# A change to a kernel

A Trainium2 kernel in Tile. Each change is traced through the code before it is run; then its result is given, and at the end why.

## The inputs

From the reference program:

~~~python
D_MODEL = 1024
BATCH = 1
SEQ = 512
DEPTH = 1
CHUNK = 64
Q_BLOCK = 128
EPS = 1e-6
FOX_HEADS = 4
FOX_DIM = 128
GDN_HEADS = 4
GDN_DK = 128
GDN_DV = 128
GDN_CONV = 4
SB_HEADS = 4
SB_DIM = 128
MEM_TOKENS = 256
MEM_HEADS = 4
MEM_DIM = 128
D_FF = 2816
FFN_CONV = 3
N_BRANCH = 3
FOX_W = FOX_HEADS * FOX_DIM
GDN_KW = GDN_HEADS * GDN_DK
GDN_VW = GDN_HEADS * GDN_DV
SB_W = SB_HEADS * SB_DIM
MEM_W = MEM_HEADS * MEM_DIM
IN_SPLITS = (
    FOX_W, FOX_W, FOX_W, FOX_HEADS,
    GDN_KW, GDN_KW, GDN_VW, GDN_HEADS, GDN_HEADS, GDN_VW,
    SB_W, SB_W, SB_W,
    N_BRANCH * D_MODEL,
)
N_IN = sum(IN_SPLITS)
kernel_name = "hybrid_fox_gdn_stickbreak_encoder"
~~~

The reference program's inputs, by name, type and shape:

~~~text
x: float32 [1, 512, 1024]
mem: float32 [1, 256, 1024]
norm_mix: float32 [1, 1024]
w_in: float32 [1, 1024, 8204]
fox_fbias: float32 [1, 4]
fox_qnorm: float32 [1, 128]
fox_knorm: float32 [1, 128]
gdn_conv: float32 [1, 4, 1536]
gdn_a_log: float32 [1, 4]
gdn_dt_bias: float32 [1, 4]
gdn_onorm: float32 [1, 128]
gate_bias: float32 [1, 3072]
w_oa: float32 [1, 512, 1024]
w_ob: float32 [1, 512, 1024]
w_oc: float32 [1, 512, 1024]
w_out: float32 [1, 1024, 1024]
norm_xq: float32 [1, 1024]
norm_mem: float32 [1, 1024]
w_mq: float32 [1, 1024, 512]
w_mkv: float32 [1, 1024, 1024]
mq_norm: float32 [1, 128]
mk_norm: float32 [1, 128]
w_mo: float32 [1, 512, 1024]
norm_ffn: float32 [1, 1024]
w_up: float32 [1, 1024, 5632]
ffn_conv: float32 [1, 3, 5632]
ffn_conv_b: float32 [1, 5632]
w_down: float32 [1, 2816, 1024]
~~~

## The kernel

This version passes the check below.

~~~python
import math
from contextlib import ExitStack
import numpy as np
import concourse.bass as bass
import concourse.tile as tile
from concourse import mybir
F32 = mybir.dt.float32
F32R = mybir.dt.float32r
BF16 = mybir.dt.bfloat16
AF = mybir.ActivationFunctionType
ALU = mybir.AluOpType
AX = mybir.AxisListType
P = 128
DB, MB, GB = 3, 3, 2
WB = (3, 2, 2)
DEFERRED = ("gk", "gq")
CROSS = "k0 q0 k1 q1 w0 k2 q2 w1 k3 q3 w2 w3 v"
ORDER = """K Q N V q R k v p0 F0 p1 F1 f0 S0 p2 S1 F2 p3 f1 e s0 S2 F3 z l f2 n0 n1 S3 n2 n3 n4 n5 f3 s1 s2
s3 n6 a0 a1 n7 c0 y0 y1 y2 y3 c1 b0 b1"""
D = 1024
T = 512
KC = D // P
M = 256
DFF = 2816
NF = DFF // P
H = 4
C = 64
EPS = 1e-6
NEG = -1e30
SCALE = P ** -0.5
COLS = {}
_n = 0
for _name, _w in (("norm_mix", 8), ("norm_mem", 8), ("norm_xq", 8), ("norm_ffn", 8),
                  ("fox_q", 1), ("fox_k", 1), ("mq", 1), ("mk", 1), ("onorm", 1),
                  ("gate_bias", 24), ("gdn_conv", 48), ("ffn_conv", 132), ("ffn_conv_b", 44),
                  ("row_bias", 1), ("row_alog", 1), ("row_sign", 1), ("eps", 1)):
    COLS[_name] = _n
    _n += _w
NCOLS = _n
CONST = {}
_n = 0
for _name, _w in (("ident", P), ("tri", P), ("mask_t", P), ("blk", 4), ("blk_low", 4), ("blk_up", 4)):
    CONST[_name] = (_n, _w)
    _n += _w
NCONST = _n
UNITS = {}
_n = 0
for _name, _w in (("gk", 4), ("gq", 4), ("rows", 1), ("gv", 4), ("f", 12), ("s", 12), ("gate0", 8), ("woa", 4),
                  ("gate2", 8), ("woc", 4), ("gz", 4), ("gate1", 8), ("wob", 4),
                  ("wout", 8), ("mq", 4), ("mk", 4), ("mv", 4), ("mo", 4), ("up", 44), ("down", 22)):
    UNITS[_name] = _n
    _n += _w
NUNITS = _n
def build(nc, tc, ctx, x_t, mem_t, w, cols_d, const_d, unit_d, out_t, dbg=None):
    cp = ctx.enter_context(tc.tile_pool(name="cp", bufs=1))
    wp = ctx.enter_context(tc.tile_pool(name="wp", bufs=3))
    sp = ctx.enter_context(tc.tile_pool(name="sp", bufs=2))
    pd = ctx.enter_context(tc.tile_pool(name="pd", bufs=DB, space=bass.MemoryType.PSUM))
    pm = ctx.enter_context(tc.tile_pool(name="pm", bufs=MB, space=bass.MemoryType.PSUM))
    pg = ctx.enter_context(tc.tile_pool(name="pg", bufs=GB, space=bass.MemoryType.PSUM))
    V, S, G, PE = nc.vector, nc.scalar, nc.gpsimd, nc.tensor
    pool = {}
    def tiles_of(which, tag, bufs, shape=(T,)):
        def alloc(name, dt=F32, n=None):
            return pool[which].tile([P, *(shape if n is None else (n,))], dt, tag=tag, name=name, bufs=bufs)
        return alloc
    work = tiles_of("work", "n", 4)
    awork = tiles_of("work", "w", 8)
    vwork = tiles_of("work", "v", 2)
    gwork = tiles_of("gdn", "gw", 7)
    gkeep = tiles_of("gdn", "gk", 18)
    atile = tiles_of("attn", "a", 16)
    hquad = tiles_of("h", "h", 4, (4, T))
    xquad = tiles_of("late", "xr", 2, (4, T))
    ztile = tiles_of("cross", "z", 18)
    nwork = tiles_of("cross", "zn", 12)
    zquad = tiles_of("cross", "zq", 4, (4, T))
    hidden = tiles_of("hidden", "hid", 2 * NF)
    ptile = tiles_of("pair", "p", 13)
    def dense_ps(name):
        return pd.tile([P, T], F32, tag="d", name=name)
    def misc_ps(name):
        return pm.tile([P, T], F32, tag="m", name=name)
    def gdn_ps(name):
        return pg.tile([P, T], F32, tag="g", name=name)
    def dump(name, ap):
        if dbg is not None and name in dbg:
            nc.sync.dma_start(dbg[name], ap)
    def exp_ln_tables():
        tc.keep_in_program_order(S.preload_act_table_set("natural_log_exp_and_others"))
    def in_one_go(after, tiles, func):
        with tc.issue_after(after.ins), tc.high_priority():
            for t in tiles:
                S.activation(t, t, func)
            exp_ln_tables()
    cols = cp.tile([P, NCOLS], F32, tag="cols", name="cols")
    const = cp.tile([P, NCONST], F32, tag="const", name="const")
    def col(name, i=0, lo=0, hi=P):
        return cols[lo:hi, COLS[name] + i:COLS[name] + i + 1]
    def cst(name):
        o, n = CONST[name]
        return const[:, o:o + n]
    eps = col("eps")
    gains = cols[:, COLS["fox_q"]:COLS["onorm"] + 1]
    ident = cst("ident")
    ones = cp.tile([P, P], F32, tag="ones", name="ones")
    ones_r = cp.tile([P, P], F32R, tag="ones_r", name="ones_r")
    units = {}
    def load_unit(u):
        raw = wp.tile([P, 1024], F32, tag="wraw", name=f"wraw{u}", bufs=WB[0])
        nc.sync.dma_start(raw, w[u])
        return raw
    def split_unit(u):
        raw = units.pop(u) if u in units else load_unit(u)
        hi = wp.tile([P, 1024], F32R, tag="whi", name=f"whi{u}", bufs=WB[1])
        lo = wp.tile([P, 1024], F32R, tag="wlo", name=f"wlo{u}", bufs=WB[2])
        S.activation(hi, raw, AF.Copy)
        V.tensor_tensor(lo, raw, hi.bitcast(F32), ALU.subtract)
        return hi, lo
    def split(src, alloc, name):
        hi = alloc(name + "h", F32R)
        lo = alloc(name + "l", F32R)
        S.activation(hi, src, AF.Copy)
        V.tensor_tensor(lo, src, hi.bitcast(F32), ALU.subtract)
        return hi, lo
    def split_scaled(src, hi, lo, g):
        S.activation(hi, src, AF.Copy, scale=g)
        V.scalar_tensor_tensor(lo, src, g, hi.bitcast(F32), ALU.mult, ALU.subtract)
        return hi, lo
    def mm3(ps, unit, blocks, xs, first, last):
        hi, lo = unit
        for i, (b, (xh, xl)) in enumerate(zip(blocks, xs)):
            PE.matmul(ps, hi[:, b], xh, start=first and i == 0, stop=False)
            PE.matmul(ps, hi[:, b], xl, start=False, stop=False)
        for i, (b, (xh, _)) in enumerate(zip(blocks, xs)):
            PE.matmul(ps, lo[:, b], xh, start=False, stop=last and i == len(xs) - 1)
    def block(i, n=P):
        return slice(i * P, i * P + n)
    def project(u, xs, name, n=T):
        ps = dense_ps(name)
        mm3(ps[:, :n], split_unit(u), [block(k) for k in range(KC)], xs, True, True)
        return ps
    def project_tokens(u, xs, name, nt):
        ps = [dense_ps(f"{name}{t}") for t in range(nt)]
        for g in range(4):
            hi, lo = split_unit(u + g)
            for t in range(nt):
                for q in range(2):
                    kc = 2 * g + q
                    s = slice(q * T, q * T + T)
                    b = slice(t * P, t * P + P)
                    xh, xl = xs[kc][0][:, b], xs[kc][1][:, b]
                    PE.matmul(ps[t], xh, hi[:, s], start=kc == 0, stop=False)
                    PE.matmul(ps[t], xh, lo[:, s], start=False, stop=False)
                    PE.matmul(ps[t], xl, hi[:, s], start=False, stop=kc == KC - 1)
        return ps
    def project_heads(u, ys, name, n=4):
        for g in range(n):
            unit = split_unit(u + g)
            for q in range(2):
                ps = dense_ps(f"{name}{2 * g + q}")
                mm3(ps, unit, [block(4 * q + k) for k in range(4)], ys, True, True)
                yield 2 * g + q, ps
    def rsqrt(ps, name, scale, n=T, work=work):
        a = work(name + "a", F32, n)
        b = work(name + "b", F32, n)
        S.activation(a, ps, AF.Ln, bias=eps, scale=scale)
        S.activation(a, a, AF.Exp, scale=-0.5)
        S.activation(b, a, AF.Square, scale=math.sqrt(scale))
        V.scalar_tensor_tensor(b, ps, EPS / scale, b, ALU.add, ALU.mult)
        V.scalar_tensor_tensor(a, b, -3.0, a, ALU.add, ALU.mult)
        return a
    def head_norm(src, name, scale, n=T, work=work, psum=misc_ps, light=False):
        sq = work(name + "s", F32, n)
        S.activation(sq, src, AF.Square)
        ps = psum(name + "p")
        if light:
            PE.matmul(ps[:, :n], ones, sq, start=True, stop=True)
        else:
            hi, lo = split(sq, lambda name, dt: work(name, dt, n), name)
            PE.matmul(ps[:, :n], ones_r, hi, start=True, stop=False)
            PE.matmul(ps[:, :n], ones_r, lo, start=False, stop=True)
        return rsqrt(ps[:, :n], name, scale, n, work)
    def sum_squares(tiles, name, eng, n=T):
        acc = work(name + "0", F32, n)
        S.activation(acc, tiles[0], AF.Square)
        for i, t in enumerate(tiles[1:]):
            sq = work(f"{name}{i + 1}", F32, n)
            S.activation(sq, t, AF.Square)
            eng.tensor_tensor(acc, acc, sq, ALU.add)
        return acc
    def load_mem(name, alloc):
        out = []
        for k in range(4):
            t = alloc(f"{name}{k}")
            nc.sync.dma_start(t, mem_t[:, k])
            out += [t[:, :M], t[:, M:]]
        return out
    def split_mem(tiles, name, alloc):
        out = []
        for k in range(0, KC, 2):
            hi = alloc(f"{name}h{k}", F32R)
            lo = alloc(f"{name}l{k}", F32R)
            for q in range(2):
                s = slice(q * M, q * M + M)
                out.append(split_scaled(tiles[k + q], hi[:, s], lo[:, s], col("norm_mem", k + q)))
        return out
    def open_pool(name, stack):
        pool[name] = stack.enter_context(tc.tile_pool(name=name, bufs=1))
    open_pool("h", ctx)
    open_pool("work", ctx)
    mixing = ExitStack()
    open_pool("attn", mixing)
    open_pool("pair", mixing)
    gdn_stage = ExitStack()
    open_pool("gdn", gdn_stage)
    nc.sync.dma_start(cols, cols_d)
    hs = []
    for k in range(KC):
        t = ptile(f"x{k}")
        nc.sync.dma_start(t, x_t[:, k])
        hs.append(t)
        if k in (0, 2, 5):
            u = UNITS["gk"] + len(units)
            units[u] = load_unit(u)
    nc.sync.dma_start(const, const_d)
    exp_ln_tables()
    V.tensor_scalar(gains, gains, -0.5, None, ALU.mult)
    G.memset(ones, 1.0)
    V.tensor_copy(ones_r, ones)
    xs, acc = [], None
    for k in range(KC):
        sq = work(f"xsq{k}")
        S.activation(sq, hs[k], AF.Square)
        xs.append(split_scaled(hs[k], gkeep(f"xh{k}", F32R), gkeep(f"xl{k}", F32R), col("norm_mix", k)))
        if acc is not None:
            V.tensor_tensor(sq, sq, acc, ALU.add)
        acc = sq
    ps = misc_ps("xps")
    PE.matmul(ps, ones, acc, start=True, stop=True)
    r_x = cp.tile([P, T], F32, tag="rh", name="r_x")
    V.tensor_scalar(r_x, rsqrt(ps, "rx", 1.0 / D), -0.5, None, ALU.mult)
    gl = cp.tile([P, H, 8], F32, tag="gl", name="gl")
    egl = cp.tile([P, H, 8], F32, tag="egl", name="egl")
    ident_b = cp.tile([P, P], BF16, tag="identb", name="identb")
    V.tensor_copy(ident_b, ident)
    mkt = cp.tile([P, P], BF16, tag="mkt", name="mkt")
    V.tensor_copy(mkt, cst("mask_t"))
    mkt2 = mkt[:, None, :].to_broadcast([P, 4, P])
    def v4(t):
        return t.rearrange("p (a b) -> p a b", a=4)
    def normalize():
        for k in range(KC):
            if k % 4 == 0:
                two = hquad(f"hh{k // 4}", F32R), hquad(f"hl{k // 4}", F32R)
            hi, lo = two[0][:, k % 4], two[1][:, k % 4]
            t = hs[k]
            V.scalar_tensor_tensor(t, t, col("norm_mix", k), r_x, ALU.mult, ALU.mult)
            S.activation(hi, t, AF.Copy)
            V.tensor_tensor(lo, t, hi.bitcast(F32), ALU.subtract)
            hs[k] = hi, lo
    conv = {}
    raws = {}
    def project_conv(g):
        raws[g] = []
        for h in range(H):
            u = UNITS[g] + h
            t = atile(f"{g}u{h}")
            if g in DEFERRED:
                V.tensor_tensor(t, project(u, xs, f"{g}{h}"), r_x, ALU.mult)
            else:
                S.activation(t, project(u, hs, f"{g}{h}"), AF.Copy)
            raws[g].append(t)
    def convolve(g, base):
        conv[g] = cs = [ptile(f"{g}{h}") for h in range(H)]
        for h in range(H):
            t, c, w = raws[g][h], conv[g][h], 4 * (base + h)
            last = S.activation(c, t, AF.Copy, scale=col("gdn_conv", w + 3))
            for i in (1, 2, 3):
                V.scalar_tensor_tensor(c[:, i:], t[:, :T - i], col("gdn_conv", w + 3 - i), c[:, i:], ALU.mult, ALU.add)
        in_one_go(last, cs, AF.Silu)
    R = 96
    rh = rl = None
    rc = cp.tile([P, 4, 3, H], F32, tag="rcol", name="rcol")
    ngc = cp.tile([P, 4, H], F32, tag="ngc", name="ngc")
    beta = cp.tile([P, 4, H], F32, tag="beta", name="beta")
    bege = cp.tile([P, 4, H], F32, tag="bege", name="bege")
    tail = cp.tile([P, 4, H], F32, tag="tail", name="tail")
    def scalars():
        nonlocal rh, rl
        ps = dense_ps("rows")
        mm3(ps[:R, :], split_unit(UNITS["rows"]), [block(k, R) for k in range(KC)], hs, True, True)
        u1 = work("rows_u")
        u2 = work("rows_e")
        msk = work("rows_m")
        ncoef = cp.tile([P, 1], F32, tag="ncoef", name="ncoef")
        G.memset(msk[0:32], 1.0)
        G.memset(msk[32:64], 0.0)
        G.memset(msk[64:96], 1.0)
        G.memset(msk[64:96, 0::C], 0.0)
        V.tensor_scalar(u1[:R], ps[:R, :], col("row_bias", 0, 0, R), col("row_sign", 0, 0, R), ALU.add, ALU.mult)
        S.activation(u2[:R], u1[:R], AF.Abs)
        S.activation(u2[:R], u2[:R], AF.Exp, scale=-1.0)
        S.activation(u2[:R], u2[:R], AF.Ln, bias=1.0)
        V.scalar_tensor_tensor(u1[:R], u1[:R], 0.0, u2[:R], ALU.max, ALU.add)
        S.activation(ncoef[:R], col("row_alog", 0, 0, R), AF.Exp)
        V.tensor_scalar(u1[:R], u1[:R], ncoef[:R], -1.0, ALU.mult, ALU.mult)
        rows = work("rows")
        V.tensor_tensor_scan(rows[:R], msk[:R], u1[:R], 0.0, ALU.mult, ALU.add)
        dump("rows", rows[:R])
        rh = cp.tile([P, T], F32R, tag="rh", name="rh")
        rl = cp.tile([P, T], F32R, tag="rl", name="rl")
        S.activation(rh[:R], rows[:R], AF.Copy)
        V.tensor_tensor(rl[:R], rows[:R], rh[:R].bitcast(F32), ALU.subtract)
        ps = misc_ps("rcol")
        for t in range(4):
            PE.transpose(ps[:, t * R:t * R + R], rows[:R, t * P:t * P + P], ident[:R, :R])
        V.tensor_copy(rc, ps[:, :4 * R].rearrange("p (a b c) -> p a b c", a=4, b=3)[:, :, :, :H])
        V.tensor_scalar(ngc, rc[:, :, 2], -1.0, None, ALU.mult)
        S.activation(beta, rc[:, :, 1], AF.Exp)
        V.tensor_tensor(bege, rc[:, :, 1], rc[:, :, 2], ALU.add)
        S.activation(bege, bege, AF.Exp)
    def select(ps, kind, h, stop=True):
        sel = sp.tile([P, P], F32R, tag="sel", name=f"sel_{kind}{h}")
        def unit(r):
            return ident[:R, r:r + 1].to_broadcast([R, P])
        if kind == "-c":
            V.tensor_scalar(sel[:R], unit(h), -1.0, None, ALU.mult)
        else:
            V.tensor_copy(sel[:R], unit(64 + h))
        PE.matmul(ps, sel[:R], rh[:R], start=True, stop=False)
        PE.matmul(ps, sel[:R], rl[:R], start=False, stop=stop)
    def blocks(name):
        return gwork(name).rearrange("p (a b) -> p a b", a=16)
    comp = blocks("comp")
    comp_low = blocks("comp_low")
    G.memset(comp_low, 0.0)
    atts = [gkeep(f"att{i}") for i in range(2)]
    prep = []
    def prep_head(h):
        cq, ck, cv = (conv[g][h] for g in ("gq", "gk", "gv"))
        rk = head_norm(ck, f"gkn{h}", 1.0, work=gwork, psum=gdn_ps, light=True)
        V.scalar_tensor_tensor(ck, ck, -0.5, rk, ALU.mult, ALU.mult)
        rq = head_norm(cq, f"gqn{h}", 1.0, work=gwork, psum=gdn_ps, light=True)
        V.scalar_tensor_tensor(cq, cq, -0.5 * SCALE, rq, ALU.mult, ALU.mult)
        q, k = cq, ck
        pt = gdn_ps(f"pt{h}")
        select(pt, "g", h)
        qg = gkeep(f"qg{h}")
        S.activation(qg, pt, AF.Exp)
        V.tensor_copy(gl[:, h, :], pt[:, C - 1::C])
        PE.matmul(v4(pt), ident_b, mkt2, start=False, stop=True, skip_group_check=True)
        et = gwork(f"et{h}")
        for t in range(4):
            s = slice(t * P, t * P + P)
            S.activation(et[:, s], pt[:, s], AF.Exp, bias=ngc[:, t, h:h + 1])
        S.activation(egl[:, h, :], gl[:, h, :], AF.Exp)
        for f in range(2):
            b = slice(f * C, f * C + C)
            V.tensor_tensor(tail[b, :, h], gl[b, h, f::2], rc[b, :, 2, h], ALU.subtract)
        S.activation(tail[:, :, h], tail[:, :, h], AF.Exp)
        pk = gdn_ps(f"pk{h}")
        pq = gdn_ps(f"pq{h}")
        for t in range(4):
            s = slice(t * P, t * P + P)
            PE.matmul(pk[:, s], k[:, s], k[:, s], start=True, stop=True)
            PE.matmul(pq[:, s], k[:, s], q[:, s], start=True, stop=True)
        hh = slice(4 * h, 4 * h + 4)
        for m in range(4):
            b = slice(m * 32, m * 32 + 32)
            V.tensor_tensor(comp[b, hh, :], v4(pk)[b, :, b], v4(et)[b, :, b], ALU.mult)
            if m % 2 == 0:
                c = slice(m * 32 + 32, m * 32 + 64)
                V.tensor_tensor(comp_low[b, hh, :], v4(pk)[b, :, c], v4(et)[b, :, c], ALU.mult)
        att = atts[h // 2][:, h % 2 * 256:h % 2 * 256 + 256].rearrange("p (a b) -> p a b", a=4)
        for f in range(2):
            b = slice(f * C, f * C + C)
            V.tensor_tensor(att[b], v4(pq)[b, :, b], v4(et)[b, :, b], ALU.mult)
        pkt = gdn_ps(f"pkt{h}")
        pvt = gdn_ps(f"pvt{h}")
        kb = gkeep(f"kb{h}")
        kt = gkeep(f"kt{h}")
        vb = gkeep(f"vb{h}")
        for t in range(4):
            s = slice(t * P, t * P + P)
            PE.transpose(pkt[:, s], k[:, s], ident)
            PE.transpose(pvt[:, s], cv[:, s], ident)
        for dst, src, c in ((kb, pkt, bege), (kt, pkt, tail), (vb, pvt, beta)):
            V.tensor_tensor(v4(dst), v4(src), c[:, :, h:h + 1].to_broadcast([P, 4, P]), ALU.mult)
        V.tensor_tensor(qg, q, qg, ALU.mult)
        prep.append((kb, kt, vb, qg, att))
    inverse = []
    bup = cp.tile([P, 4, H, 4], F32, tag="bup", name="bup")
    def eliminate():
        low = [ptile(f"low{f}").rearrange("p (j i) -> p j i", j=32) for f in range(2)]
        inv = gwork("inv")
        nc.scalar.dma_start(inv, unit_d)
        inv = inv.rearrange("p (i c) -> p i c", i=32)
        for f in range(2):
            s = slice(16 * f, 16 * f + 16)
            V.transpose(low[f].rearrange("p j i -> p i j"),
                        comp[:, :, None, s].to_broadcast([P, 16, 2, 16]).rearrange("p h c i -> p i h c"))
        bl = cp.tile([P, 32], F32, tag="bl", name="bl")
        V.transpose(bl, beta.rearrange("p t h -> p h t")[:, :, :, None].to_broadcast([P, H, 4, 2]))
        for f in range(2):
            V.tensor_tensor(low[f], low[f], bl[:, None, 16 * f:16 * f + 16].to_broadcast([P, 32, 16]), ALU.mult)
        V.tensor_tensor(bup, beta[:, :, :, None].to_broadcast([P, 4, H, 4]),
                        cst("blk_up")[:, None, None, :].to_broadcast([P, 4, H, 4]), ALU.mult)
        for j in range(31):
            n, m = 31 - j, j // 2 + 1
            t = gwork(f"tmp{j}")[:, :n * m].rearrange("p (a b) -> p a b", a=n)
            for f in range(2):
                a, b = max(j + 1, 16 * f), 16 * f + 16
                if a < b:
                    V.tensor_tensor(t[:, a - j - 1:b - j - 1], low[f][:, j, a - 16 * f:, None].to_broadcast([P, b - a, m]),
                                    inv[:, j, None, :m].to_broadcast([P, b - a, m]), ALU.mult)
            V.tensor_tensor(inv[:, j + 1:, :m], inv[:, j + 1:, :m], t, ALU.subtract)
        xcomp = blocks("xcomp")
        ycomp = blocks("ycomp")
        inverse[:] = xcomp, ycomp
        V.transpose(xcomp.rearrange("p h (c e) -> p c h e", e=2), inv.rearrange("p i c -> p c i"))
        V.transpose(ycomp, xcomp)
    def expand(dst, src, blk, h):
        G.tensor_tensor(dst.rearrange("p (t m c) -> p t m c", t=4, m=4),
                        src[:, 4 * h:4 * h + 4, None, :].to_broadcast([P, 4, 4, 32]),
                        cst(blk)[:, None, :, None].to_broadcast([P, 4, 4, 32]), ALU.mult)
    gdn = []
    def last_level():
        xcomp, ycomp = inverse
        bts, ys = [], []
        for h in range(H):
            bts.append(gwork(f"bt{h}"))
            expand(bts[h], comp_low, "blk_low", h)
        ps = gdn_ps("t1p")
        for h in range(H):
            for t in range(4):
                o = (4 * h + t) * 32
                PE.matmul(ps[:, o:o + 32], bts[h][:, t * P:t * P + P], xcomp[:, 4 * h + t], start=True, stop=True)
        for h in range(H):
            ys.append(gwork(f"y{h}"))
            expand(ys[h], ycomp, "blk", h)
            V.tensor_tensor(bts[h].rearrange("p (t m c) -> p t m c", t=4, m=4),
                            ps[:, h * P:h * P + P].rearrange("p (t c) -> p t c", t=4)[:, :, None, :].to_broadcast([P, 4, 4, 32]),
                            bup[:, :, h, :, None].to_broadcast([P, 4, 4, 32]), ALU.mult)
        ps = gdn_ps("yp")
        for h in range(H):
            for t in range(4):
                o = (4 * h + t) * 32
                PE.matmul(ps[:, o:o + 32], bts[h][:, t * P:t * P + P], ycomp[:, 4 * h + t], start=True, stop=True)
        for h in range(H):
            for m in (0, 2):
                b = slice(m * 32, m * 32 + 32)
                S.activation(v4(ys[h])[b, :, m * 32 + 32:m * 32 + 64],
                             ps[b, h * P:h * P + P].rearrange("p (t c) -> p t c", t=4), AF.Copy, scale=-1.0)
        for h in range(H):
            kb, kt, vb, qg, att = prep[h]
            y = ys[h]
            dump(f"y{h}", y)
            pu = gdn_ps(f"pu{h}")
            pw = gdn_ps(f"pw{h}")
            for t in range(4):
                s = slice(t * P, t * P + P)
                PE.matmul(pu[:, s], y[:, s], vb[:, s], start=True, stop=True)
                PE.matmul(pw[:, s], kb[:, s], y[:, s], start=True, stop=True)
            S.activation(vb, pu, AF.Copy)
            S.activation(kb, pw, AF.Copy)
            gdn.append((vb, kb, qg, att, kt))
    st = [None] * H
    def scan(n):
        t, f = divmod(n, 2)
        b = slice(f * C, f * C + C)
        s = slice(t * P, t * P + P)
        cc = slice(n * C, n * C + C)
        sts = gwork(f"st{n}")
        vns = gwork(f"vn{n}")
        for h in range(H):
            u, wt, qg, att, kt = gdn[h]
            ps = gdn_ps(f"sc{n}{h}")
            if n:
                vn = vns[:, h * P:h * P + P]
                PE.matmul(ps[b, :P], wt[:, cc], st[h], start=True, stop=True)
                V.tensor_tensor(vn[b], u[b, s], ps[b, :P], ALU.subtract)
                vnb = vn[b]
                PE.matmul(ps[:, 256:256 + C], st[h], qg[:, cc], start=True, stop=False)
            else:
                vnb = u[b, s]
            PE.matmul(ps[:, 256:256 + C], vnb, att[b, t], start=n == 0, stop=True)
            S.activation(qg[:, cc], ps[:, 256:256 + C], AF.Copy)
            if n < 7:
                PE.matmul(ps[:, P:2 * P], kt[b, s], vnb, start=True, stop=True)
                s2 = sts[:, h * P:h * P + P]
                if n:
                    V.scalar_tensor_tensor(s2, st[h], egl[:, h, n:n + 1], ps[:, P:2 * P], ALU.mult, ALU.add)
                else:
                    V.tensor_copy(s2, ps[:, P:2 * P])
                st[h] = s2
    def qkv_head(u, h, name, norm, alloc):
        out = alloc(h)
        for which in range(2):
            ps = project(u + 3 * h + which, hs, f"{name}{which}{h}")
            t = out[which]
            if norm is None:
                S.activation(t, ps, AF.Copy, scale=1.0 if which else SCALE)
            else:
                S.activation(t, ps, AF.Copy)
                r = head_norm(t, f"{name}n{which}{h}", 1.0 / P)
                V.scalar_tensor_tensor(t, t, col(norm[which]), r, ALU.mult, ALU.mult)
        ps = project(u + 3 * h + 2, hs, f"{name}v{h}")
        t = vwork(f"{name}vt{h}")
        S.activation(t, ps, AF.Copy)
        ps = misc_ps(f"{name}vp{h}")
        for j in range(4):
            s = slice(j * P, j * P + P)
            PE.transpose(ps[:, s], t[:, s], ident)
        S.activation(out[2], ps, AF.Copy)
        return out
    def packed(name, kinds):
        out, half = [], None
        for i, dt in enumerate(kinds):
            a, c = awork(f"{name}{i}0", dt), awork(f"{name}{i}2", dt)
            if half is None or half[0] != dt:
                t = awork(f"{name}{i}1", dt)
                b, half = t[:, :256], (dt, t[:, 256:])
            else:
                b, half = half[1], None
            out.append([a[:, 384:], b, a[:, :384], c])
        return out
    ya = []
    fox = [None] * H
    def fox_head(h):
        fq, fk, fv = fox[h]
        pc = misc_ps(f"fc{h}")
        select(pc, "-c", h)
        dms, pts = packed(f"fd{h}", (F32, F32))
        for i, dm in enumerate(dms):
            S.activation(dm, pc[:, :P * (i + 1)], AF.Identity, bias=rc[:, i, 0, h:h + 1])
            G.affine_select(dm[:, i * P:], dm[:, i * P:], [[-1, P]], ALU.is_ge, NEG, base=0, channel_multiplier=1)
        out = misc_ps(f"fo{h}")
        for i, dm in enumerate(dms):
            n = P * (i + 1)
            q = slice(i * P, i * P + P)
            ps = misc_ps(f"fs{h}{i}")
            PE.matmul(ps[:, :n], fq[:, q], fk[:, :n], start=True, stop=True)
            V.scalar_tensor_tensor(dm, ps[:, :n], SCALE, dm, ALU.mult, ALU.add)
            mx = sp.tile([P, 2], F32, tag="mx", name=f"fm{h}{i}", bufs=4)
            V.tensor_reduce(mx[:, 0:1], dm, AX.X, ALU.max, negate=True)
            S.activation(dm, dm, AF.Exp, bias=mx[:, 0:1], accum_out=mx[:, 1:2])
            V.reciprocal(mx[:, 1:2], mx[:, 1:2])
            V.tensor_scalar(dm, dm, mx[:, 1:2], None, ALU.mult)
            ps = misc_ps(f"fT{h}{i}")
            for j in range(i + 1):
                s = slice(j * P, j * P + P)
                PE.transpose(ps[:, s], dm[:, s], ident)
            pt = pts[i]
            if i % 2:
                S.activation(pt, ps[:, :n], AF.Copy)
            else:
                V.tensor_copy(pt, ps[:, :n])
            for j in range(i + 1):
                PE.matmul(out[:, q], fv[:, j * P:j * P + P], pt[:, j * P:j * P + P], start=j == 0, stop=j == i)
        ya.append(split(out, atile, f"ya{h}"))
    def fox_tiles(h):
        return [atile(f"f{i}{h}") for i in range(3)]
    def fox_qkv(h):
        fox[h] = qkv_head(UNITS["f"], h, "f", ("fox_q", "fox_k"), fox_tiles)
    mixed = []
    def mix(b, wo, ys, halves=(0, 1)):
        for half in halves:
            gate = [ptile(f"gate{b}{half}{i}") for i in range(4)]
            for i in range(4):
                m = 4 * half + i
                ps = project(UNITS[f"gate{b}"] + m, hs, f"g{b}{m}")
                last = S.activation(gate[i], ps, AF.Identity, bias=col("gate_bias", 8 * b + m))
            in_one_go(last, gate, AF.Sigmoid)
            for i, ps in project_heads(UNITS[wo] + 2 * half, ys, f"{wo}{half}", 2):
                m = 4 * half + i
                V.tensor_tensor(gate[i], gate[i], ps, ALU.mult)
                if len(mixed) < KC:
                    mixed.append(gate[i])
                else:
                    V.tensor_tensor(mixed[m], mixed[m], gate[i], ALU.add)
    tri_r = cp.tile([P, 2, P], F32R, tag="tri_r", name="tri_r")
    V.tensor_copy(tri_r[:, 0], cst("tri"))
    V.tensor_scalar(tri_r[:, 1], ones, -1.0, None, ALU.mult)
    yc = []
    stick = [None] * H
    def stick_head(h):
        sq, sk, sv = stick[h]
        e_t, h_t, a_t = (t[::-1] for t in packed(f"s{h}", (F32R, F32R, F32)))
        later = []
        for j in range(3, -1, -1):
            n = T - j * P
            ps = misc_ps(f"sz{h}{j}")[:, :n]
            PE.matmul(ps, sk[:, j * P:j * P + P], sq[:, j * P:], start=True, stop=True)
            e, eh, ef = e_t[j], h_t[j], a_t[j]
            S.activation(ef, ps, AF.Abs)
            S.activation(ef, ef, AF.Exp, scale=-1.0)
            S.activation(ef, ef, AF.Ln, bias=1.0)
            V.scalar_tensor_tensor(ef, ps, 0.0, ef, ALU.max, ALU.add)
            G.affine_select(ef[:, :P], ef[:, :P], [[1, P]], ALU.is_gt, 0.0, base=0, channel_multiplier=-1)
            S.activation(eh, ef, AF.Copy)
            V.tensor_tensor(e, ef, eh.bitcast(F32), ALU.subtract)
            PE.matmul(ps, tri_r[:, 0], eh, start=False, stop=False, skip_group_check=True)
            PE.matmul(ps, tri_r[:, 0], e, start=False, stop=not later, skip_group_check=True)
            for i, (o, lh, ll) in enumerate(later):
                o -= j * P
                PE.matmul(ps[:, o:], tri_r[:, 1], lh, start=False, stop=False, skip_group_check=True)
                PE.matmul(ps[:, o:], tri_r[:, 1], ll, start=False, stop=i == len(later) - 1, skip_group_check=True)
            later.append((j * P, eh, e))
            aj = a_t[j]
            S.activation(aj, ps, AF.Exp)
            G.affine_select(aj[:, :P], aj[:, :P], [[1, P]], ALU.is_gt, 0.0, base=0, channel_multiplier=-1)
        ps = misc_ps(f"so{h}")
        for j in range(4):
            s = slice(j * P, j * P + P)
            PE.matmul(ps[:, j * P:], sv[:, s], a_t[j], start=j == 0, stop=j == 3)
        yc.append(split(ps, atile, f"yc{h}"))
    def stick_tiles(h):
        return [ptile(f"s{i}{h}") for i in range(3)]
    def stick_qkv(h):
        stick[h] = qkv_head(UNITS["s"], h, "s", None, stick_tiles)
    sz, yb = [], []
    def silu_gate():
        sz.extend(atile(f"sz{h}") for h in range(H))
        for h in range(H):
            ps = project(UNITS["gz"] + h, hs, f"gz{h}")
            last = S.activation(sz[h], ps, AF.Copy)
        in_one_go(last, sz, AF.Silu)
    def delta_out(h):
        o = gdn[h][2]
        dump(f"oT{h}", o)
        r = head_norm(o, f"on{h}", 1.0 / P)
        V.tensor_tensor(r, r, sz[h], ALU.mult)
        y = vwork(f"yb{h}")
        V.scalar_tensor_tensor(y, o, col("onorm"), r, ALU.mult, ALU.mult)
        yb.append(split(y, atile, f"yb{h}"))
    for step in ORDER.split():
        step, h = step[0], int(step[1:] or 0)
        {"p": prep_head, "F": fox_qkv, "f": fox_head, "S": stick_qkv, "s": stick_head, "n": scan,
         "e": lambda h: eliminate(), "l": lambda h: last_level(),
         "K": lambda h: project_conv("gk"), "Q": lambda h: project_conv("gq"), "V": lambda h: project_conv("gv"),
         "k": lambda h: convolve("gk", 4), "q": lambda h: convolve("gq", 0), "v": lambda h: convolve("gv", 8),
         "N": lambda h: normalize(), "R": lambda h: scalars(), "z": lambda h: silu_gate(),
         "a": lambda h: mix(0, "woa", ya, (h,)), "c": lambda h: mix(2, "woc", yc, (h,)),
         "y": delta_out, "b": lambda h: mix(1, "wob", yb, (h,))}[step](h)
    gdn_stage.close()
    ms = []
    for m in range(KC):
        dump(f"mixed{m}", mixed[m])
        if m % 4 == 0:
            hi4, lo4 = hquad(f"msh{m}", F32R), hquad(f"msl{m}", F32R)
        hi, lo = hi4[:, m % 4], lo4[:, m % 4]
        S.activation(hi, mixed[m], AF.Copy)
        V.tensor_tensor(lo, mixed[m], hi.bitcast(F32), ALU.subtract)
        ms.append((hi, lo))
    mixing.close()
    open_pool("late", ctx)
    cross = ExitStack()
    open_pool("cross", cross)
    xr = []
    for i in range(2):
        t = xquad(f"xr{i}")
        nc.sync.dma_start(t, x_t[:, 4 * i:4 * i + 4])
        xr += [t[:, m] for m in range(4)]
    mem_sb = load_mem("mem_sb", ztile)
    quad = []
    def residual(ps, x_in, m, name, gain, acc, alloc):
        V.tensor_tensor(x_in, ps, x_in, ALU.add)
        sq = work(f"{name}s{m}")
        S.activation(sq, x_in, AF.Square)
        if acc is not None:
            V.tensor_tensor(sq, sq, acc, ALU.add)
        if m % 4 == 0:
            quad[:] = [alloc(f"{name}h{m}", F32R), alloc(f"{name}l{m}", F32R)]
        return split_scaled(x_in, quad[0][:, m % 4], quad[1][:, m % 4], col(gain, m)), sq
    xs_mem = split_mem(mem_sb, "mem", ztile)
    acc = sum_squares(mem_sb, "memq", V, M)
    ps = misc_ps("memps")
    PE.matmul(ps[:, :M], ones, acc, start=True, stop=True)
    for t in range(2):
        PE.matmul(ps[:, M + t:M + t + 1], acc[:, t * P:t * P + P], ones[:, 0:1], start=True, stop=True)
    r_mem = ztile("r_mem")
    V.tensor_scalar(r_mem[:, :M + 2], rsqrt(ps[:, :M + 2], "rmem", 1.0 / D, M + 2), -0.5, None, ALU.mult)
    acc = None
    xq = []
    for m in range(KC):
        ps = project(UNITS["wout"] + m, ms, f"wo{m}")
        s, acc = residual(ps, xr[m], m, "xq", "norm_xq", acc, zquad)
        dump(f"x2{m}", xr[m])
        xq.append(s)
    x2 = xr
    ps = misc_ps("xqps")
    PE.matmul(ps, ones, acc, start=True, stop=True)
    r_xq = cp.tile([P, T], F32, tag="rh", name="r_xq")
    V.tensor_scalar(r_xq, rsqrt(ps, "rxq", 1.0 / D), -0.5, None, ALU.mult)
    def memory_key(h):
        ps = project(UNITS["mk"] + h, xs_mem, f"mk{h}", M)
        if h % 2 == 0:
            mem_k.append(ztile(f"memk{h}"))
        kn = mem_k[h // 2][:, h % 2 * M:h % 2 * M + M]
        V.tensor_tensor(kn, ps[:, :M], r_mem[:, :M], ALU.mult)
        r = head_norm(kn, f"mkn{h}", 1.0 / P, M, work=nwork, light=True)
        V.scalar_tensor_tensor(kn, kn, col("mk"), r, ALU.mult, ALU.mult)
    def memory_query(h):
        ps = project(UNITS["mq"] + h, xq, f"mq{h}")
        q = ztile(f"mqT{h}")
        V.tensor_tensor(q, ps, r_xq, ALU.mult)
        r = head_norm(q, f"mqn{h}", 1.0 / P, work=nwork, light=True)
        V.scalar_tensor_tensor(q, q, col("mq"), r, ALU.mult, ALU.mult)
        qs.append(q)
    def memory_weights(h):
        halves = []
        k = mem_k[h // 2][:, h % 2 * M:h % 2 * M + M]
        for g in range(2):
            ps = misc_ps(f"msc{h}{g}").rearrange("p (a b) -> p a b", a=2)
            p = nwork(f"mp{h}{g}").rearrange("p (a b) -> p a b", a=2)
            mx = sp.tile([P, 4], F32, tag="mx", name=f"mm{h}{g}", bufs=4)
            for i in range(2):
                PE.matmul(ps[:, i], qs[h][:, (2 * g + i) * P:(2 * g + i) * P + P], k, start=True, stop=True)
            V.tensor_reduce(mx[:, 0:2], ps, AX.X, ALU.max)
            V.tensor_scalar(mx[:, 0:2], mx[:, 0:2], -SCALE, None, ALU.mult)
            for i in range(2):
                S.activation(p[:, i], ps[:, i], AF.Exp, bias=mx[:, i:i + 1], scale=SCALE, accum_out=mx[:, 2 + i:3 + i])
            V.reciprocal(mx[:, 2:4], mx[:, 2:4])
            for i in range(2):
                V.tensor_scalar(p[:, i], p[:, i], mx[:, 2 + i:3 + i], None, ALU.mult)
            ps = gdn_ps(f"mT{h}{g}").rearrange("p (a b) -> p a b", a=2)
            for i in range(2):
                for j in range(2):
                    PE.transpose(ps[:, j, i * P:i * P + P], p[:, i, j * P:j * P + P], ident)
            pt = awork(f"mpt{h}{g}")
            S.activation(pt, ps.rearrange("p a b -> p (a b)"), AF.Copy)
            halves.append(pt)
        pts.append(halves)
    def memory_values():
        for t, ps in enumerate(project_tokens(UNITS["mv"], xs_mem, "mv", 2)):
            v = vwork(f"memv{t}")
            S.activation(v, ps, AF.Copy, scale=r_mem[:, M + t:M + t + 1])
            mem_v.append(v)
    mem_k, mem_v, qs, pts = [], [], [], []
    for step in CROSS.split():
        {"k": memory_key, "q": memory_query, "w": memory_weights, "v": lambda h: memory_values()}[step[0]](int(step[1:] or 0))
    ym = []
    for h in range(H):
        ps = dense_ps(f"mo{h}")
        for g in range(2):
            for j in range(2):
                PE.matmul(ps[:, g * 256:g * 256 + 256], mem_v[j][:, h * P:h * P + P], pts[h][g][:, j * 256:j * 256 + 256],
                          start=j == 0, stop=j == 1)
        ym.append(split(ps, ztile, f"ym{h}"))
    acc = None
    x3, xf = x2, []
    for m, ps in project_heads(UNITS["mo"], ym, "wmo"):
        s, acc = residual(ps, x2[m], m, "xf", "norm_ffn", acc, hquad)
        dump(f"x3{m}", x3[m])
        xf.append(s)
    ps = misc_ps("xfps")
    PE.matmul(ps, ones, acc, start=True, stop=True)
    r_f = cp.tile([P, T], F32, tag="rl", name="r_f")
    V.tensor_scalar(r_f, rsqrt(ps, "rf", 1.0 / D), -0.5, None, ALU.mult)
    cross.close()
    open_pool("hidden", ctx)
    hid = []
    for m in range(NF):
        ab = []
        for z in range(2):
            j = m + NF * z
            ps = project(UNITS["up"] + 2 * m + z, xf, f"up{j}")
            u = awork(f"u{j}")
            V.tensor_tensor(u, ps, r_f, ALU.mult)
            c = awork(f"uc{j}")
            S.activation(c, u, AF.Identity, bias=col("ffn_conv_b", j), scale=col("ffn_conv", 3 * j + 2))
            for s in (1, 2):
                V.scalar_tensor_tensor(c[:, s:], u[:, :T - s], col("ffn_conv", 3 * j + 2 - s), c[:, s:], ALU.mult, ALU.add)
            ab.append(c)
        S.activation(ab[0], ab[0], AF.Silu)
        V.tensor_tensor(ab[1], ab[0], ab[1], ALU.mult)
        hid.append(split(ab[1], hidden, f"hid{m}"))
    unit = None
    for m in range(KC):
        ps = dense_ps(f"dn{m}")
        k = 0
        while k < NF:
            c = m * NF + k
            if c % 8 == 0:
                unit = split_unit(UNITS["down"] + c // 8)
            n = min(8 - c % 8, NF - k)
            mm3(ps, unit, [block(c % 8 + i) for i in range(n)], hid[k:k + n], k == 0, k + n == NF)
            k += n
        o = awork(f"out{m}")
        V.tensor_tensor(o, ps, x3[m], ALU.add)
        nc.sync.dma_start(out_t[m], o)
def constants():
    i = np.arange(P)
    c = np.zeros((P, NCONST), np.float32)
    def put(name, a):
        o = CONST[name][0]
        c[:, o:o + P] = a
    put("ident", np.eye(P))
    put("tri", np.where(i[:, None] >= i[None, :], -1.0, 0.0))
    same = i[:, None] // C == i[None, :] // C
    put("mask_t", np.where(same & (i[None, :] >= i[:, None]), 0.0, NEG))
    o = CONST["blk"][0]
    c[:, o:o + 4] = i[:, None] // 32 == np.arange(4)[None, :]
    o = CONST["blk_low"][0]
    c[:, o:o + 4] = (i[:, None] // 32 + 1 == np.arange(4)[None, :]) & (i[:, None] // 32 % 2 == 0)
    o = CONST["blk_up"][0]
    c[:, o:o + 4] = (i[:, None] // 32 == 1 + np.arange(4)[None, :]) & (i[:, None] // 32 % 2 == 1)
    return c
def unit_columns():
    i = np.arange(P)
    return (np.arange(32)[None, :, None] == 2 * np.arange(16)[None, None, :] + (i % 2)[:, None, None]).reshape(P, T).astype(np.float32)
def layout(inputs):
    f = np.float32
    g = {k: np.asarray(v) for k, v in inputs.items()}
    def tiles(a, n):
        k, m = a.shape
        t = a.reshape(k // P, P, m // P, P).transpose(2, 0, 1, 3).reshape(-1, 8, P, P)
        t = t.transpose(0, 2, 1, 3).reshape(-1, P, 1024)
        assert t.shape[0] == n, t.shape
        return t
    def tokens(a):
        return a.reshape(4, 2, P, 512).transpose(0, 2, 1, 3).reshape(4, P, 1024)
    def by_head(a):
        return tiles(a, 12).reshape(3, H, P, 1024).transpose(1, 0, 2, 3).reshape(12, P, 1024)
    wi = g["w_in"][0]
    w = np.empty((NUNITS, P, 1024), f)
    def put(name, t):
        w[UNITS[name]:UNITS[name] + t.shape[0]] = t
    put("mk", tiles(g["w_mkv"][0][:, :512], 4))
    put("mv", tokens(g["w_mkv"][0][:, 512:]))
    put("gq", tiles(wi[:, 1540:2052], 4))
    put("gk", tiles(wi[:, 2052:2564], 4))
    put("gv", tiles(wi[:, 2564:3076], 4))
    put("gz", tiles(wi[:, 3084:3596], 4))
    put("f", by_head(wi[:, :1536]))
    put("s", by_head(wi[:, 3596:5132]))
    for b in range(3):
        put(f"gate{b}", tiles(wi[:, 5132 + 1024 * b:5132 + 1024 * (b + 1)], 8))
    put("woa", tiles(g["w_oa"][0], 4))
    put("wob", tiles(g["w_ob"][0], 4))
    put("woc", tiles(g["w_oc"][0], 4))
    put("wout", tiles(g["w_out"][0], 8))
    put("mq", tiles(g["w_mq"][0], 4))
    put("mo", tiles(g["w_mo"][0], 4))
    up = tiles(g["w_up"][0], 44)
    put("up", up.reshape(2, NF, P, 1024).transpose(1, 0, 2, 3).reshape(44, P, 1024))
    put("down", tiles(g["w_down"][0], 22))
    ws = np.zeros((P, KC, P), f)
    for r, c in ((0, 1536), (32, 3076), (64, 3080)):
        ws[:, :, r:r + 4] = wi[:, c:c + 4].reshape(KC, P, 4).transpose(1, 0, 2)
    put("rows", ws.reshape(1, P, 1024))
    cols = np.zeros((P, NCOLS), f)
    def pc(name, a):
        a = a.reshape(-1, P).T
        cols[:, COLS[name]:COLS[name] + a.shape[1]] = a
    for n in ("norm_mix", "norm_mem", "norm_xq", "norm_ffn", "gate_bias", "ffn_conv_b"):
        pc(n, g[n][0])
    pc("fox_q", g["fox_qnorm"][0])
    pc("fox_k", g["fox_knorm"][0])
    pc("mq", g["mq_norm"][0])
    pc("mk", g["mk_norm"][0])
    pc("onorm", g["gdn_onorm"][0])
    pc("gdn_conv", g["gdn_conv"][0].reshape(4, 12, P).transpose(1, 0, 2))
    pc("ffn_conv", g["ffn_conv"][0].reshape(3, 44, P).transpose(1, 0, 2))
    o = COLS["row_bias"]
    cols[0:4, o] = g["fox_fbias"][0]
    cols[64:68, o] = g["gdn_dt_bias"][0]
    cols[64:68, COLS["row_alog"]] = g["gdn_a_log"][0]
    o = COLS["row_sign"]
    cols[0:64, o] = -1.0
    cols[64:96, o] = 1.0
    cols[:, COLS["eps"]] = EPS
    x_t = np.ascontiguousarray(g["x"][0].T.reshape(KC, P, T).transpose(1, 0, 2))
    mem_t = np.ascontiguousarray(g["mem"][0].T.reshape(4, 2, P, M).transpose(2, 0, 1, 3).reshape(P, 4, T))
    return {"x_t": x_t, "mem_t": mem_t, "w": w, "cols": cols, "const": constants(), "unit": unit_columns()}
def kernel(**inputs):
    import concourse.bacc as bacc
    from concourse.bass_utils import run_bass_kernel_spmd
    arrays = layout(inputs)
    nc = bacc.Bacc("TRN2", target_bir_lowering=False, num_devices=1)
    args = [nc.dram_tensor(n, a.shape, F32, kind="ExternalInput").ap() for n, a in arrays.items()]
    out = nc.dram_tensor("out", (KC, P, T), F32, kind="ExternalOutput").ap()
    with tile.TileContext(nc, schedule_with_timeline_sim=True) as tc, ExitStack() as ctx:
        build(nc, tc, ctx, *args, out)
    r = run_bass_kernel_spmd(nc, [arrays], core_ids=[0])
    o = np.asarray(r.results[0]["out"]).reshape(D, T)
    return np.ascontiguousarray(o.T)[None]
~~~

## The check

Each version is built for the chip and then run in the instruction-level simulator with its race detector on. The run must end, and the outputs must be finite and agree with the reference within bounds. A version can fail by a data race, a semaphore race, a deadlock, NaN or inf, wrong values, a read of memory that it has not written, or a refusal by the build. The simulator fills memory that was never written with NaN and refuses most reads of bytes that still belong to an earlier tile. Tile gives a tile its slot at its first write; tiles of one tag take their slots in the order in which the code first writes them, while other ready work may be reordered; a deadlock over slots is found when the kernel is built. The race detector takes semaphore waits and drains, with what follows from them, as order. Queue order serves between TensorE's matmuls and transposes, except in the row-tile case below; on another engine it does not order a compute instruction's write after an earlier compute instruction's read, whatever the distance. It also counts as data races, when nothing orders them, two engines on one PSUM bank and 32-partition quadrant, reads included; two matmuls from different row tiles of one tiling mode into one bank and quadrant; and two Pool instructions in which different Q7 cores both read or both write the same 16 partitions, the cores being counted from each operand's start partition. A wait on an engine's compute instruction covers its earlier compute instructions. Most reads of SBUF or PSUM bytes last written under another tensor's name are refused, padding included.

## Change 1, to the kernel above

~~~diff
--- before.py
+++ after.py
@@ -13,6 +13,8 @@
 P = 128
 DB, MB, GB = 3, 3, 2
 WB = (3, 2, 2)
+FYP = (7, 12, 14)
+GW = 7
 DEFERRED = ("gk", "gq")
 CROSS = "k0 q0 k1 q1 w0 k2 q2 w1 k3 q3 w2 w3 v"
 ORDER = """K Q N V q R k v p0 F0 p1 F1 f0 S0 p2 S1 F2 p3 f1 e s0 S2 F3 z l f2 n0 n1 S3 n2 n3 n4 n5 f3 s1 s2
@@ -67,16 +69,17 @@
     work = tiles_of("work", "n", 4)
     awork = tiles_of("work", "w", 8)
     vwork = tiles_of("work", "v", 2)
-    gwork = tiles_of("gdn", "gw", 7)
-    gkeep = tiles_of("gdn", "gk", 18)
-    atile = tiles_of("attn", "a", 16)
+    gwork = tiles_of("gdn", "gw", GW)
+    gkeep = tiles_of("gdn", "gk", 14)
+    ftile = tiles_of("attn", "f", FYP[0])
+    ytile = tiles_of("attn", "y", FYP[1])
     hquad = tiles_of("h", "h", 4, (4, T))
     xquad = tiles_of("late", "xr", 2, (4, T))
     ztile = tiles_of("cross", "z", 18)
     nwork = tiles_of("cross", "zn", 12)
     zquad = tiles_of("cross", "zq", 4, (4, T))
     hidden = tiles_of("hidden", "hid", 2 * NF)
-    ptile = tiles_of("pair", "p", 13)
+    ptile = tiles_of("pair", "p", FYP[2])
     def dense_ps(name):
         return pd.tile([P, T], F32, tag="d", name=name)
     def misc_ps(name):
@@ -265,7 +268,7 @@
         raws[g] = []
         for h in range(H):
             u = UNITS[g] + h
-            t = atile(f"{g}u{h}")
+            t = ytile(f"{g}u{h}")
             if g in DEFERRED:
                 V.tensor_tensor(t, project(u, xs, f"{g}{h}"), r_x, ALU.mult)
             else:
@@ -337,6 +340,8 @@
     G.memset(comp_low, 0.0)
     atts = [gkeep(f"att{i}") for i in range(2)]
     prep = []
+    def by_token(dst, src, c, h):
+        V.tensor_tensor(v4(dst), v4(src), c[:, :, h:h + 1].to_broadcast([P, 4, P]), ALU.mult)
     def prep_head(h):
         cq, ck, cv = (conv[g][h] for g in ("gq", "gk", "gv"))
         rk = head_norm(ck, f"gkn{h}", 1.0, work=gwork, psum=gdn_ps, light=True)
@@ -378,17 +383,16 @@
             V.tensor_tensor(att[b], v4(pq)[b, :, b], v4(et)[b, :, b], ALU.mult)
         pkt = gdn_ps(f"pkt{h}")
         pvt = gdn_ps(f"pvt{h}")
-        kb = gkeep(f"kb{h}")
         kt = gkeep(f"kt{h}")
         vb = gkeep(f"vb{h}")
         for t in range(4):
             s = slice(t * P, t * P + P)
             PE.transpose(pkt[:, s], k[:, s], ident)
             PE.transpose(pvt[:, s], cv[:, s], ident)
-        for dst, src, c in ((kb, pkt, bege), (kt, pkt, tail), (vb, pvt, beta)):
-            V.tensor_tensor(v4(dst), v4(src), c[:, :, h:h + 1].to_broadcast([P, 4, P]), ALU.mult)
+        S.activation(kt, pkt, AF.Copy)
+        by_token(vb, pvt, beta, h)
         V.tensor_tensor(qg, q, qg, ALU.mult)
-        prep.append((kb, kt, vb, qg, att))
+        prep.append((kt, vb, qg, att))
     inverse = []
     bup = cp.tile([P, 4, H, 4], F32, tag="bup", name="bup")
     def eliminate():
@@ -453,7 +457,7 @@
                 S.activation(v4(ys[h])[b, :, m * 32 + 32:m * 32 + 64],
                              ps[b, h * P:h * P + P].rearrange("p (t c) -> p t c", t=4), AF.Copy, scale=-1.0)
         for h in range(H):
-            kb, kt, vb, qg, att = prep[h]
+            kt, vb, qg, att = prep[h]
             y = ys[h]
             dump(f"y{h}", y)
             pu = gdn_ps(f"pu{h}")
@@ -461,10 +465,15 @@
             for t in range(4):
                 s = slice(t * P, t * P + P)
                 PE.matmul(pu[:, s], y[:, s], vb[:, s], start=True, stop=True)
-                PE.matmul(pw[:, s], kb[:, s], y[:, s], start=True, stop=True)
+            by_token(y, y, bege, h)
+            for t in range(4):
+                s = slice(t * P, t * P + P)
+                PE.matmul(pw[:, s], kt[:, s], y[:, s], start=True, stop=True)
+            wt = gwork(f"wt{h}")
             S.activation(vb, pu, AF.Copy)
-            S.activation(kb, pw, AF.Copy)
-            gdn.append((vb, kb, qg, att, kt))
+            S.activation(wt, pw, AF.Copy)
+            by_token(kt, kt, tail, h)
+            gdn.append((vb, wt, qg, att, kt))
     st = [None] * H
     def scan(n):
         t, f = divmod(n, 2)
@@ -558,9 +567,9 @@
                 V.tensor_copy(pt, ps[:, :n])
             for j in range(i + 1):
                 PE.matmul(out[:, q], fv[:, j * P:j * P + P], pt[:, j * P:j * P + P], start=j == 0, stop=j == i)
-        ya.append(split(out, atile, f"ya{h}"))
+        ya.append(split(out, ytile, f"ya{h}"))
     def fox_tiles(h):
-        return [atile(f"f{i}{h}") for i in range(3)]
+        return [ftile(f"f{i}{h}") for i in range(3)]
     def fox_qkv(h):
         fox[h] = qkv_head(UNITS["f"], h, "f", ("fox_q", "fox_k"), fox_tiles)
     mixed = []
@@ -614,14 +623,14 @@
         for j in range(4):
             s = slice(j * P, j * P + P)
             PE.matmul(ps[:, j * P:], sv[:, s], a_t[j], start=j == 0, stop=j == 3)
-        yc.append(split(ps, atile, f"yc{h}"))
+        yc.append(split(ps, ytile, f"yc{h}"))
     def stick_tiles(h):
         return [ptile(f"s{i}{h}") for i in range(3)]
     def stick_qkv(h):
         stick[h] = qkv_head(UNITS["s"], h, "s", None, stick_tiles)
     sz, yb = [], []
     def silu_gate():
-        sz.extend(atile(f"sz{h}") for h in range(H))
+        sz.extend(ftile(f"sz{h}") for h in range(H))
         for h in range(H):
             ps = project(UNITS["gz"] + h, hs, f"gz{h}")
             last = S.activation(sz[h], ps, AF.Copy)
@@ -633,7 +642,7 @@
         V.tensor_tensor(r, r, sz[h], ALU.mult)
         y = vwork(f"yb{h}")
         V.scalar_tensor_tensor(y, o, col("onorm"), r, ALU.mult, ALU.mult)
-        yb.append(split(y, atile, f"yb{h}"))
+        yb.append(split(y, ytile, f"yb{h}"))
     for step in ORDER.split():
         step, h = step[0], int(step[1:] or 0)
         {"p": prep_head, "F": fox_qkv, "f": fox_head, "S": stick_qkv, "s": stick_head, "n": scan,
~~~

### Trace

1. The hunks in order.
   - Constants: adds `FYP = (7, 12, 14)` and `GW = 7`.
   - Allocators: `gw` stays at 7 slots through `GW`, and `gk` goes from 18 to 14. `atile` (16) becomes `ftile` (tag `f`, 7) and `ytile` (tag `y`, 12) in pool `attn`. `ptile` goes from 13 to 14.
   - `project_conv`: raw tiles move to `ytile`.
   - `by_token`: a new helper holding the broadcast multiply.
   - `prep_head`: `kb` is dropped, `kt` becomes a plain ScalarE copy of `pkt`, `vb` is scaled by `beta`, and the tuple has four items.
   - `last_level`: unpacks four items, scales `y` by `bege`, uses `kt` as the stationary operand of `pw`, evacuates `pw` to a new `gw` tile `wt{h}`, then scales `kt` by `tail`.
   - `ya`, `yc` and `yb` go to `ytile`; the fox tiles and `sz` go to `ftile`.

2. Space. Every tile of these tags is [P, 512] in four bytes, 2 KiB per partition. `gk` loses 4 slots, `attn` goes from 16 to 19, `pair` gains 1, and `gw` is unchanged. The net is -4 + 3 + 1 = 0 slots while the three pools are open together. Space closes.

3. Names. `atile` is gone. Its users were `project_conv`, `ya`, `fox_tiles`, `yc`, `silu_gate` and `yb`, and all six are renamed in the diff. `FYP` and `GW` are module-level. `by_token` is defined before `prep_head` and uses `v4`, defined earlier. Closed.

4. Algebra of the moved scale. Before, `kb[j,d] = K[j,d]*bege[j]` and `pw[d,i] = sum_j kb[j,d]*y[j,i]`. After, `y[j,i]` is multiplied by `bege[j]` and `kt[j,d]` is bare K, which gives the same sum. Is `y` still needed unscaled? `pu` reads it in the first `t` loop, written before `by_token(y, y, bege, h)`, and Tile records that write-after-read. `kt` is scaled by `tail` only after the `pw` matmuls, and `scan` reads the scaled `kt` through `gdn`. Both in-place multiplies use identical input and output patterns in SBUF on VectorE, and `S.activation(kt, pkt, AF.Copy)` reads PSUM on ScalarE, which is legal. The values close.

5. Tag `gk`, 14 slots. From `prep_head` on it holds `att0`, `att1`, and per head `qg`, `kt`, `vb`: 2 + 4*3 = 14. Those stay live to the end of the GDN stage, so 14 matches that period exactly. The older total was 2 + 4*4 = 18. Are there other users of the tag? Yes, in the opening loop: `xs.append(split_scaled(hs[k], gkeep(f"xh{k}", F32R), gkeep(f"xl{k}", F32R), col("norm_mix", k)))`. No hunk touches that line.

6. Run that loop with `KC = D // P = 8`. Within each trip `hi` is written first, then `lo`.
   - k=0: `xh0` takes slot 0, `xl0` slot 1.
   - k=1: slots 2 and 3.
   - k=3: slots 6 and 7.
   - k=6: `xh6` takes slot 12, `xl6` slot 13. All 14 are now held.
   - k=7: `xh7` is the 15th tile and `xl7` the 16th. Each needs an earlier tile of the tag to be released.

   With 18 slots these sixteen fitted, leaving two over.

7. Can any of the first fourteen be released before `xh7` is written? `xs` is read by `project(u, xs, f"{g}{h}")` for `g in DEFERRED`, that is `gk` and `gq`, steps `K` and `Q`. Each `project` calls `mm3` over all eight blocks: `for i, (b, (xh, xl)) in enumerate(zip(blocks, xs))`. Eight projections (gk0 to gk3, gq0 to gq3) each read `xh0` and, through i=7, `xh7` and `xl7`. A tile's release depends on all its accessors, so `xh0` is held until the gq3 projection has read it.

8. Follow the cycle. `S.activation(hi, src, AF.Copy, scale=g)` for `xh7` waits for a `gk` slot. The earliest slot is freed after gq3's matmuls on that slot's tile. Could TensorE get that far without `xh7`? In gk0 the first loop's i=7 matmul reads `xh7`, so it cannot run. Even `xl0`, read only in the first loop, needs its gq3 read.

   Could the scheduler take the later projections' early matmuls first? Each projection writes a `pd` tile of tag `d`, which has `DB` = 3 slots. gk0, gk1 and gk2 can fill those, none can finish without `xh7`, and none is evacuated by `V.tensor_tensor(t, project(...), r_x, ALU.mult)`. The gk3 projection has no PSUM slot, so gq3 is never reached. The cycle is `xh7` → a `gk` slot → gq3 → a `pd` slot → gk0's completion → `xh7`.

9. Does the weight path offer another way out? `whi` and `wlo` have two slots each, so at most two units' halves can be held at once while the projections sit unfinished. That tightens the cycle. The only freed buffers at this stage are the `work` squares, of another tag in another pool. The slots of `gk` cannot be borrowed from `ytile` or `ptile`, since here, without `offset=`, slots are shared only within a tag. The suspicion stands: there is no schedule in which `xh7` gets a slot.

10. Remaining tags, briefly.
   - Tag `y`: the raws of K, Q and V are 12 tiles in 12 slots. Later `ya0` to `ya3` take 8, and `yc0` and `yc1` take 4. `yc2` must wait for `a0` and `a1`, whose `mix` reads only `ya`, gates and weights, so that wait has an exit.
   - Tag `f`: heads 2 and 3 hold six tiles and `sz0` the seventh; `sz1` to `sz3` wait for `fox_head(2)`, which does not read `sz`.
   - Tag `gw` in `last_level`: each `wt{h}` is first written after head h's `pw`, the last read of `y{h}`, so `y0` is released before `wt0` needs a slot. In `scan` the four `wt` leave three slots, for the last state, `vn` and the new state: at n=1 these are `st0`, `vn1`, `st1`; at n=2, `vn2` and `st2` reuse `st0` and `vn1`; at n=7 only `vn7` is written. No cycle is found there.

11. Weighing. The arithmetic, operands, space and the other tags close. The `gk` count does not: sixteen tiles that must coexist are given fourteen slots, and the first reader needs all sixteen before any is released. It holds on every schedule and comes before any later fault could matter. The forecast is a deadlock over slots, found when the kernel is built.

Verdict before the run: it deadlocks (chance of passing: 3 in 100).

### Result

The version deadlocked.

~~~text
DeadlockException: Deadlock detected!
Tile wraw5_367 (needed by I-368, InstDMACopy from kernel.py::114) is waiting for a slot of tag 'wraw' of pool 'wp' (bufs=3); all of that tag's slots are held by wraw2_109, wraw3_301, wraw4_334.
Tile whi2_270 (needed by I-272, InstActivation from kernel.py::120) is waiting for a slot of tag 'whi' of pool 'wp' (bufs=2); all of that tag's slots are held by whi0_208, whi1_239.
Tile xh7_170 (needed by I-172, InstActivation from kernel.py::130) is waiting for a slot of tag 'gk' of pool 'gdn' (bufs=14); all of that tag's slots are held by xh0_122, xh1_128, xh2_135, xh3_142, xh4_149, xh5_156, xh6_163, xl0_123, xl1_129, xl2_136, xl3_143, xl4_150, xl5_157, xl6_164.
Tile sel_-c0_1192 (needed by I-1193, InstTensorScalarPtr from kernel.py::331) is waiting for a slot of tag 'sel' of pool 'sp' (bufs=2); all of that tag's slots are held by sel_g0_786, sel_g1_1001.
If the tiles on a line above must be live at the same time, raise bufs= for their tag or give some of them another tag.
  line 893, in kernel: with tile.TileContext(nc, schedule_with_timeline_sim=True) as tc, ExitStack() as ctx:
~~~

## Trying a fix

Steps 5 to 8 found this fault. `xh7_170` waits for tag `gk` with `bufs=14`, held by `xh0` to `xh6` and `xl0` to `xl6`. `whi2_270`, `wraw5_367` and `sel_-c0_1192` are backlog behind it. The opening loop needs two slots from elsewhere; `gw` is still empty there.

~~~diff
--- before.py
+++ after.py
@@ -236,5 +236,6 @@
         sq = work(f"xsq{k}")
         S.activation(sq, hs[k], AF.Square)
-        xs.append(split_scaled(hs[k], gkeep(f"xh{k}", F32R), gkeep(f"xl{k}", F32R), col("norm_mix", k)))
+        keep = gkeep if k < KC - 1 else gwork
+        xs.append(split_scaled(hs[k], keep(f"xh{k}", F32R), keep(f"xl{k}", F32R), col("norm_mix", k)))
         if acc is not None:
             V.tensor_tensor(sq, sq, acc, ALU.add)
~~~

Seven pairs fill the fourteen `gk` slots, and `xh7` with `xl7` take two of the seven in `gw`. Both are released after the `gq` projections, before `prep_head` needs more than `comp_low` from that tag. No slot is added, so space is unchanged. The new tag counts close by hand. The main risk is a hidden wait: `sz1` needs `fox_head(2)`, written after the `Silu` group and its table preload, whose ordering could close a cycle. Chance of passing: 80 in 100.

The patched version passed the check.

The pass confirms that `xh7` and `xl7` fit in `gw` and that no tag of the patched version deadlocks, the feared wait of `sz1` included; it was not run on a chip. The patch cures the fault for the check and keeps the whole change. It gives up two `gw` slots until the `gq` projections have read them. Tag `f`, with seven slots and no user before the fox heads, was another place.

## Why change 1 failed

The deciding rule is that tiles of one tag share its `bufs` slots, as the message shows, and that a slot returns only when every access to its tile is done. Before the change `gk` had 18 slots, enough for both the opening loop and `prep_head`; the new count was fitted to `prep_head` alone.

On a chip. The build stops while the instructions are being ordered, so no program exists and nothing reaches a chip.

The trace in hindsight. Steps 6 and 7 decided it, with the cycle of step 8. Step 8's route is wrong in one link: "gk0, gk1 and gk2 can fill those" fails, since `whi2` never got a slot. Only gk0 and gk1 had weights, and `whi`, not `pd`, stops progress, as step 9 half corrects. Step 9 is false in "The only freed buffers at this stage are the `work` squares": `wraw` is held by units 2, 3 and 4, so `wraw0` and `wraw1` were freed too. Step 10 is false in "reads only `ya`, gates and weights": `mix` also reads `hs`. The patched version settles that the other tags' counts build. No second fault showed.

To carry over. When a tag's slot count is cut to fit one phase, count every other caller of that allocator, unedited lines included, and check whether the first reader needs all its tiles before any can be released.
